# Two layers: differential attention and convolution, then gated-delta and forgetting attention

A Trainium2 kernel in raw Bass, and a series of changes to it. Each change is traced through the code, then its result is given.

The sync engine streams 197 weight tiles of 1024 columns through two `raw` slots. For each tile the scalar engine writes a rounded high half into one of four `wring` slots, and a subtraction on the vector or GpSimd engine writes the low half, so that `product` forms each matmul from three partial products in PSUM. `hi_ready` and `lo_ready` count per ring slot, with `slot_round(t)` as the value that means tile t, while `tile_used` and `evacuated` count consumed tiles and drained banks. In the first layer the scalar, vector and tensor engines walk the same list from `even_order()`, each acting on the kinds it knows. Semaphores order the shared buffers `hbuf`, `sqb`, `pbuf`, `wbuf` and `ub`, also between instructions of one engine.

## The inputs

The reference program's inputs, by name, type and shape:

~~~text
x: float32 [1, 512, 1024]
mix_norm_w: float32 [2, 1024]
ffn_norm_w: float32 [2, 1024]
final_norm_w: float32 [1024]
w_in_even: float32 [1, 1024, 2560]
conv_w: float32 [1, 31, 512]
conv_b: float32 [1, 512]
conv_ln_w: float32 [1, 512]
conv_ln_b: float32 [1, 512]
lambda_q1: float32 [1, 64]
lambda_k1: float32 [1, 64]
lambda_q2: float32 [1, 64]
lambda_k2: float32 [1, 64]
diff_subln_w: float32 [1, 128]
gdn_conv_w: float32 [1, 4, 1536]
w_in_odd: float32 [1, 1024, 3596]
gdn_a_log: float32 [1, 4]
gdn_dt_bias: float32 [1, 4]
gdn_norm_w: float32 [1, 128]
fox_forget_bias: float32 [1, 4]
w_out: float32 [2, 1024, 1024]
w_gate: float32 [2, 1024, 2816]
w_up: float32 [2, 1024, 2816]
w_down: float32 [2, 2816, 1024]
~~~

## The kernel

This version passes the check below. Parts that the changes do not touch are left out, as marked.

~~~python
import math
import numpy as np
import concourse.bass as bass
from concourse import mybir
P = 128
S = 512
D = 1024
NB = S // P
KD = D // P
FF = 2816
KF = FF // P
H = 4
TAPS, GTAPS = 31, 4
TILE = 1024
BIG = -1.0e30
T_IN0 = 0
T_OUT0 = T_IN0 + 20
T_GU0 = T_OUT0 + KD
T_DN0 = T_GU0 + 2 * KF
T_IN1 = T_DN0 + KF
T_OUT1 = T_IN1 + 29
T_GU1 = T_OUT1 + KD
T_DN1 = T_GU1 + 2 * KF
N_TILES = T_DN1 + KF
# ... lines 25 to 29 left out
E_OUT1 = E_IN1 + 28
E_GU1 = E_OUT1 + KD
E_DN1 = E_GU1 + 2 * KF
HEAD_TILE = 4
RING = 4
HI_AFTER = (1, 3, 5, 7)
RAW = 2
LATE = KF % RING
V_NORM = 0
V_CONVW = 40
V_CONVB = V_CONVW + 4 * TAPS + 4
V_LNW = V_CONVB + 4
V_LNB = V_LNW + 4
V_SUBLN = V_LNB + 4
V_GCONV = V_SUBLN + 1
V_GNORM = V_GCONV + 12 * GTAPS
V_LAM = V_GNORM + 1
V_STACK = V_LAM + 4
N_VEC = V_STACK + 32
OUT_DVE = 5
GROUPS, SHIFTS, TAP_STEPS = 4, 4, 8
REPLICATE_AFTER = (13, 19, 23, 25)
UNROLLED = 28
PAD, REP = TAPS - 1, S + 4 * TAP_STEPS - 4
LAG = 6
FILL_STEPS = 75
FOX_RATE = 1.5
NORM_EVERY = 2
LEVELS = [1, 2, 4, 8, 16, 32, 64]
def odd_tile(e):
    return T_IN1 + e + (1 if e >= HEAD_TILE else 0)
PE_STEPS, ACT_STEPS, DVE_STEPS, POOL_STEPS = 25, 17, 18, 3
STEP_T0, STEP_Z1, STEP_W, STEP_V, STEP_O, STEP_S = 3, 4, 21, 22, 23, 24
SLOTS = (("g", 0, 0), ("g", 0, 1), ("q", 2), ("q", 3), ("g", 1, 0), ("g", 1, 1), ("q", 4), ("q", 5), ("c", 0), ("g", 2, 0), ("g", 2, 1),
         ("q", 6), ("q", 7), ("c", 1), ("g", 3, 0), ("g", 3, 1), ("c", 2), ("c", 3))
HEAD_SLOTS = (("q", 0), ("q", 1))
QK_TILE_1 = T_IN0 + 5
def slot_tile(n):
    return T_IN0 + 6 + n - sum(s[0] == "c" for s in SLOTS[:n])
def even_order():
    order = []
    for j in range(4):
        order += [("cw", j), ("norm", 0), ("v", j)] if j == 3 else [("v", j), ("cw", j)]
    order.append(("v_evac", 0))
    order += [("qk", (0, part)) for part in range(4)] + [("qk_evac", 0)]
    order += [("qk", (1, 0)), ("qk", (1, 1)), ("rope", 0), ("qk", (1, 2)), ("qk", (1, 3)), ("qk_evac", 1)]
    for n, slot in enumerate(SLOTS):
        kind = slot[0]
        last = SLOTS[n - 1] if n else ("q", 1)
        after = [[], [], [], []]
        if last[0] == "q":
            after[0].append(("rope", last[1]))
        if last[0] == "g" and last[2] == 1:
            after[0].append(("gate", last[1]))
        if 3 <= n < 17:
            after[1].append(("diff_t", n - 3))
        if 2 <= n < 17:
            after[1].append(("diff_w", n - 2))
        if last[0] != "c":
            after[1].append(("lo", QK_TILE_1 + RING if not n else slot_tile(n - 1) + RING))
        if 1 <= n < 17:
            after[2].append(("diff_s", n - 1))
            after[3].append(("diff_m", n - 1))
        if n in (6, 10, 14):
            after[2].append(("diff_v", (n - 6) // 4))
        if n == 16:
            after[3] += [("sub_sum", 0), ("sub_ms", 0), ("sub_root", 0)]
        if n == 17:
            after[0] += [("diff_t", 14), ("diff_w", 15), ("sub_rec", 0), ("sub_bc", 0)]
            after[1] += [("sub_mul", 0), ("sub_bc", 1), ("sub_hi", 0)]
            after[2] += [("diff_t", 15), ("sub_mul", 1), ("sub_lo", 0), ("sub_hi", 1), ("sub_bc", 2)]
            after[3] += [("diff_v", 3), ("sub_mul", 2), ("sub_hi", 2), ("sub_lo", 1)]
        for part in range(4):
            if kind == "c":
                order.append(("conv", (slot[1], part)))
            elif kind == "q":
                order.append(("qk", (slot[1], part)))
            else:
                order.append(("val_gate", (n, part)))
            order += after[part]
        order.append({"c": ("conv_evac", slot[1]), "q": ("qk_evac", slot[1]), "g": ("gate_evac", n)}[kind])
    order += [("sub_lo", 2), ("sub_sum", 1), ("ln_sum", 0), ("sub_ms", 1), ("sub_root", 1), ("sub_rec", 1), ("out_heads", (0, 0, 3)),
              ("sub_bc", 3)]
    order += [("ln_centre", c) for c in range(4)]
    order += [("sub_mul", 3), ("sub_hi", 3), ("sub_lo", 3), ("out_heads", (1, 0, 3)), ("out_heads", (2, 0, 3)), ("ln_var_sum", 0), ("out_heads", (3, 0, 3)), ("ln_var", 0), ("ln_root", 0),
              ("ln_rec", 0), ("out_heads", (0, 3, 4)), ("out_heads", (1, 3, 4)), ("ln_bc", 0), ("out_heads", (2, 3, 4)), ("out_heads", (3, 3, 4))]
    for c in range(4):
        order += [("ln_scale", c), ("conv_silu", c)]
        if c:
            order.append(("conv_lo", c - 1))
    return order + [("conv_lo", 3)]
def fox_order():
    order = [("fox_cb", 0), ("fox_s", 0), ("fox_s", 1), ("fox_m", 0), ("fox_m", 1)]
    for u in range(H * NB):
        h, i = u // NB, u % NB
        if i == 1 and h < H - 1:
            order.append(("fox_cb", h + 1))
        if u + 2 < H * NB:
            order.append(("fox_s", u + 2))
        order += [("fox_p", u), ("fox_t", u)]
        if u + 2 < H * NB:
            order.append(("fox_m", u + 2))
        if i == 0 and h:
            order.append(("fox_v", h - 1))
    return order + [("fox_v", H - 1)]
def odd_order():
    def tile(e):
        return [("tile", (e, part)) for part in range(4)] + [("evac", e)]
# ... lines 138 to 166 left out
LAMBDA_INIT = 0.8 - 0.6 * math.exp(-0.3 * 0)
# ... lines 168 to 193 left out
def build(nc, x_d, w_d, vec_d, row_d, const_d, rope_d, out_d):
    f32, f32r, i32, bf16 = mybir.dt.float32, mybir.dt.float32r, mybir.dt.int32, mybir.dt.bfloat16
    ALU, ACT, AX = mybir.AluOpType, mybir.ActivationFunctionType, mybir.AxisListType
    DH = 128
    SC_FOX = float(DH) ** -0.5
    SC_DIFF = 0.125
    size = {f32: 4, f32r: 4, bf16: 2}
    def at(name, shape, dt, offset):
        t = nc.alloc_sbuf_tensor_at(name, [P] + list(shape), dt, offset=offset)
        return t, offset + (int(np.prod(shape)) * size[dt] + 31) // 32 * 32
# ... lines 204 to 221 left out
    TOP = 229344
# ... lines 223 to 299 left out
    PS = nc.alloc_psum_tensor("PS", [P, 8, S], f32)
# ... lines 301 to 303 left out
    def over_heads(ap):
        return ap.unsqueeze(1).broadcast_to([P, H, P])
    def per_head(ap):
        return ap.unsqueeze(2).broadcast_to([P, H, P])
    def blk(b):
        return slice(b * P, (b + 1) * P)
    def hd(ps_bank):
        return PS[:, ps_bank].rearrange("p (h c) -> p h c", h=H)
    def vcol(n):
        return vec[:, n:n + 1]
    def conv_bank(c):
        return 2 + SLOTS.index(("c", c)) % 2
    sems = {}
    def sem(name):
        if name not in sems:
            sems[name] = nc.alloc_semaphore(name)
        return sems[name]
    def slot_round(t):
        return t // RING + 1
    x_loaded = [sem(f"x_loaded{n}") for n in range(4)]
# ... lines 324 to 336 left out
    UNITS = [(h, i) for h in range(H) for i in range(NB)]
    FINAL = 4
    QK_BANK = [4, 5] + [2 + n % 2 for n, s in enumerate(SLOTS) if s[0] == "q"]
    QK_TILE = [T_IN0 + 4, T_IN0 + 5] + [slot_tile(n) for n, s in enumerate(SLOTS) if s[0] == "q"]
    DIFF_T, DIFF_V = 0, 1
    SUB_BANK, SUB_STAT = (5, 4, 5, 7), (4, 6)
    LN_MEAN, LN_VAR, LN_BC = 4, 5, 4
    SUB_COLS = ((0, 12), (12, 16))
    FOX_T, FOX_V = 2, 3
    block = nc.Block()
    block.__enter__()
    @block.sync
    def _(sp):
        def load_x(n):
            sp.dma_start(xT[:, 2 * n:2 * n + 2], x_d[:, 2 * n:2 * n + 2]).then_inc(x_loaded[n], 16)
        sp.dma_start(vec[:], vec_d).then_inc(vec_loaded, 16)
        load_x(0)
        sp.dma_start(raw[:, 0], w_d[0]).then_inc(raw_loaded[0], 16)
        load_x(1)
        sp.dma_start(raw[:, 1], w_d[1]).then_inc(raw_loaded[1], 16)
        for n in range(2, 4):
            load_x(n)
        sp.dma_start(consts[:, 0:3].rearrange("p a b -> p (a b)"), const_d[:, 0:3 * P]).then_inc(const_loaded, 16)
        sp.dma_start(rowv[0:1, :], row_d).then_inc(small_loaded, 16)
        def replicate(c):
            sp.wait_ge(sem("gated"), c + 1)
            if c in (1, 2):
                sp.wait_ge(sem("conv_mm"), c)
            elif c == 3:
                sp.wait_ge(tile_used, T_OUT0)
            dst = reps3 if c == 3 else reps
            for sh in range(SHIFTS):
                for g in range(GROUPS):
                    sp.dma_start(dst[32 * sh:32 * sh + 32, g], ub[c % 2][32 * g:32 * g + 32, sh:sh + REP]).then_inc(sem(f"replicated{c}"), 16)
        for t in range(RAW, UNROLLED):
            sp.wait_ge(hi_ready[(t - RAW) % RING], slot_round(t - RAW))
            sp.wait_ge(lo_ready[(t - RAW) % RING], slot_round(t - RAW))
            sp.dma_start(raw[:, t % RAW], w_d[t]).then_inc(raw_loaded[t % RAW], 16)
            if t == RING - 1:
                sp.dma_start(rope[:], rope_d).then_inc(rope_loaded, 16)
                sp.dma_start(consts[:, 3:].rearrange("p a b -> p (a b)"), const_d[:, 3 * P:]).then_inc(sem("masks_loaded"), 16)
            if t in REPLICATE_AFTER:
                replicate(REPLICATE_AFTER.index(t))
        with sp.Fori(UNROLLED // RING, N_TILES // RING) as r:
            for j in range(RING):
                behind = (j - RAW) % RING
                done = r if j < RAW else r + 1
                sp.wait_ge(hi_ready[behind], done)
                sp.wait_ge(lo_ready[behind], done)
                src = w_d[bass.ds(r * RING + j, 1)].rearrange("a p c -> (a p) c")
                sp.dma_start(raw[:, j % RAW], src).then_inc(raw_loaded[j % RAW], 16)
        for t in range(N_TILES // RING * RING, N_TILES):
            sp.wait_ge(hi_ready[(t - RAW) % RING], slot_round(t - RAW))
            sp.wait_ge(lo_ready[(t - RAW) % RING], slot_round(t - RAW))
            sp.dma_start(raw[:, t % RAW], w_d[t]).then_inc(raw_loaded[t % RAW], 16)
        for n in (0, 1, 5, 2, 3, 6, 4, 7):
            if n < OUT_DVE:
                sp.wait_ge(sem("out_ready"), n + 1)
            else:
                sp.wait_ge(sem("out_ready_pool"), n - OUT_DVE + 1)
            sp.dma_start(out_d[:, n], outT[:, n]).then_inc(out_done, 16)
        sp.wait_ge(out_done, 16 * KD)
    @block.gpsimd
    def _(pool):
        def lo(t):
            pool.wait_ge(hi_ready[t % RING], slot_round(t))
            if t >= RING:
                pool.wait_ge(tile_used, t - RING + 1)
            nc.gpsimd.tensor_tensor(wring[:, t % RING, 1], raw[:, t % RAW], wring[:, t % RING, 0].bitcast(f32),
                                    ALU.subtract).then_inc(lo_ready[t % RING], 1)
        def add_squares(s, n):
            if n == 0:
# ... lines 409 to 463 left out
    def _(act):
        def hi(t):
            act.wait_ge(raw_loaded[t % RAW], 16 * (t // RAW + 1))
            if t >= RING:
                act.wait_ge(tile_used, t - RING + 1)
            nc.scalar.activation(wring[:, t % RING, 0], raw[:, t % RAW], ACT.Copy).then_inc(hi_ready[t % RING], 1)
        def feed(s, n):
            if s < FINAL:
# ... lines 472 to 480 left out
        def norm_root(s):
            act.wait_ge(norm_ms, s + 1)
            nc.scalar.activation(nst[:], nst[:], ACT.Sqrt).then_inc(norm_sqrt, 1)
        def ffn(s, tg, eg, last):
            g0 = KF * s
            with act.Fori(0, KF // 2) as r:
                for c in range(2):
# ... lines 488 to 490 left out
                    for u in range(2):
                        j = 2 * c + u
                        t = tg + RING + j
                        if u:
                            act.wait_ge(sem("ffn_mul"), done)
                            nc.scalar.activation(AA[:, bass.ds(r * 2 + c, 1), 0].rearrange("p a b -> p (a b)"),
                                                 ubuf[:, c], ACT.Copy).then_inc(sem("ffn_hi"), 1)
                        act.wait_ge(raw_loaded[t % RAW], r * (16 * RING // RAW) + 16 * (t // RAW + 1))
                        act.wait_ge(tile_used, r * RING + (t - RING + 1))
                        nc.scalar.activation(wring[:, t % RING, 0], raw[:, t % RAW], ACT.Copy).then_inc(hi_ready[t % RING], 1)
            td = tg + 2 * KF
            whole = KF // RING - (1 if last else 0)
            with act.Fori(0, whole) as r:
                for j in range(RING):
                    t = td + RING + j
                    act.wait_ge(raw_loaded[t % RAW], r * (16 * RING // RAW) + 16 * (t // RAW + 1))
                    act.wait_ge(tile_used, r * RING + (t - RING + 1))
                    nc.scalar.activation(wring[:, t % RING, 0], raw[:, t % RAW], ACT.Copy).then_inc(hi_ready[t % RING], 1)
            for t in range(td + RING + whole * RING, td + KF + (0 if last else RING - LATE)):
                hi(t)
# ... lines 511 to 514 left out
        def diff_exp(u):
            n = (u % NB + 1) * P
            for m in range(2):
                act.wait_ge(sem("diff_max"), u + 1)
                if u >= 2 and m == 0:
                    act.wait_ge(sem("diff_w"), u - 1)
                nc.scalar.activation(pbuf[:, u % 2, m, 0:n], PS[:, 4 + 2 * (u % 2) + m, 0:n], ACT.Exp,
                                     bias=amax[:, u % 2, m:m + 1],
                                     accum_out=asum[:, u % 2, m:m + 1]).then_inc(sem("diff_exp"), 1)
        def wt_copy(u, sem_t, sem_c, dst, bank, sem_pv):
            h, i = UNITS[u]
            act.wait_ge(sem(sem_t), u + 1)
            if h >= 2 and i == 0:
                act.wait_ge(sem(sem_pv), h - 1)
            nc.scalar.activation(dst[:, h % 2, 0:i + 1, blk(i)],
                                 PS[:, bank, 0:(i + 1) * P].rearrange("p (j c) -> p j c", c=P),
                                 ACT.Copy).then_inc(sem(sem_c), 1)
        for kind, a in even_order():
            if kind == "qk" and a == (0, 0):
                act.wait_ge(sem("masks_loaded"), 16)
                nc.scalar.activation(mask16[:, 0], ident, ACT.Copy).then_inc(sem("mask16"), 1)
                nc.scalar.activation(mask16[:, 1], cmask, ACT.Copy).then_inc(sem("mask16"), 1)
            if kind == "v":
                hi(a + RING)
            elif kind == "norm":
                norm_root(0)
            elif kind == "v_evac":
                act.wait_ge(sem("lam_sum"), 1)
                nc.scalar.activation(lam[:, 4:6], PS[:, 6, 0:2], ACT.Exp).then_inc(sem("lam_exp"), 1)
            elif kind == "qk_evac":
                hi(QK_TILE[a] + RING)
            elif kind == "gate_evac":
                c, m = SLOTS[a][1:]
                hi(slot_tile(a) + RING)
                if m:
                    act.wait_ge(evacuated, slot_tile(a) + 1)
                    nc.scalar.activation(sqb[:, c % 2], sqb[:, c % 2], ACT.Sigmoid).then_inc(sem("gate_sig"), 1)
            elif kind == "conv_evac":
                act.wait_ge(sem("conv_mm"), a + 1)
                nc.scalar.activation(cacc[:, a], PS[:, conv_bank(a)], ACT.Identity, bias=vcol(V_CONVB + a)).then_inc(sem("conv_done"), 1)
            elif kind == "diff_m":
                diff_exp(a)
            elif kind == "diff_t":
                wt_copy(a, "diff_t", "diff_wt", WT, DIFF_T, "diff_pv")
            elif kind == "diff_v":
                act.wait_ge(sem("diff_pv"), a + 1)
                nc.scalar.activation(oT[:, a], PS[:, DIFF_V], ACT.Copy)
                nc.scalar.activation(osq[:, a], PS[:, DIFF_V], ACT.Square).then_inc(sem("diff_osq"), 1)
            elif kind == "ln_centre":
                act.wait_ge(sem("ln_centred"), a + 1)
                nc.scalar.activation(lnsq[:, a], cacc[:, a], ACT.Square).then_inc(sem("ln_sq"), 1)
            elif kind == "ln_root":
                act.wait_ge(sem("ln_var"), 1)
                nc.scalar.activation(lst[:, 4:8], lst[:, 4:8], ACT.Sqrt).then_inc(sem("ln_root"), 1)
            elif kind == "conv_silu":
                act.wait_ge(sem("ln_scaled"), a + 1)
                nc.scalar.activation(ytmp[:, a], cacc[:, a], ACT.Silu, bias=vcol(V_LNB + a),
                                     scale=vcol(V_LNW + a)).then_inc(sem("y_tmp"), 1)
                act.wait_ge(sem("y_tmp"), a + 1)
# ... lines 574 to 594 left out
        def tok_copy(m):
            act.wait_ge(sem("tok_t"), m + 1)
            nc.scalar.activation((ktok, vtok)[m // 4][:, :, m % 4], PS[:, 4 + m % 2].rearrange("p (b c) -> p b c", b=NB),
                                 ACT.Copy).then_inc(sem("tok_ready"), 1)
        for e in range(12):
# ... lines 600 to 615 left out
            dst = (qT[:, h], kT[:, h], sqb[:, e % 2])[e // 4]
            nc.scalar.activation(dst, hbuf[:, e % 2], ACT.Silu).then_inc(sem("gsilu"), 1)
            if e < 8:
                act.wait_ge(sem("gsilu"), e + 1)
                if e >= 2:
                    act.wait_ge(sem("l2_mm"), e - 1)
                nc.scalar.activation(sqb[:, e % 2], dst, ACT.Square).then_inc(sem("gsq"), 1)
            if e == 6:
                act.wait_ge(sem("gate_args"), 1)
# ... lines 625 to 634 left out
        def gdn(i, k):
            st, j = i % 2, i // 2
            X, Y = 4 + 2 * st, 5 + 2 * st
            Zb, Tb, Rb = gbufs[st][0], gbufs[st][1], gbufs[st][2]
            def run(pe_step, out, bank, func=ACT.Copy, **kw):
                act.wait_ge(gdn_mm[st], j * PE_STEPS + pe_step + 1)
                nc.scalar.activation(out, hd(bank), func, **kw).then_inc(gdn_act[st], 1)
# ... lines 642 to 660 left out
        def fox_exp(u):
            n = (u % NB + 1) * P
            act.wait_ge(sem("fox_min"), u + 1)
            if u >= 2:
                act.wait_ge(sem("fox_t"), u - 1)
            nc.scalar.activation(fbuf[:, u % 2, 0:n], tbuf[:, u % 2, 0:n], ACT.Exp, bias=amax[:, 0, u % 2:u % 2 + 1],
                                 scale=-1.0, accum_out=asum[:, 0, u % 2:u % 2 + 1]).then_inc(sem("fox_exp"), 1)
# ... lines 668 to 711 left out
    def _(dve):
        V = nc.vector
        seq = [0]
        def link(ins):
            seq[0] += 1
            ins.then_inc(dchain, 1)
            dve.wait_ge(dchain, seq[0])
        def feed_mul_(s, n):
            if n >= 2:
                dve.wait_ge(h_ready, KD * s + n - 1)
            V.tensor_scalar(hbuf[:, n % 2], xT[:, n], vcol(V_NORM + KD * s + n), None, ALU.mult).then_inc(feed_mul, 1)
        def feed_lo(s, n):
            dve.wait_ge(feed_hi, KD * s + n + 1)
            V.tensor_tensor(HH[:, n, 1], hbuf[:, n % 2], HH[:, n, 0].bitcast(f32), ALU.subtract).then_inc(h_ready, 1)
        def norm_finish(s, bank):
            dve.wait_ge(norm_sum, s + 1)
            V.tensor_scalar(nst[:], PS[:, bank, 0:NB], 1.0 / D, 1e-6, ALU.mult, ALU.add).then_inc(norm_ms, 1)
            dve.wait_ge(norm_sqrt, s + 1)
            V.reciprocal(rtok[:], nst[:]).then_inc(norm_tok, 1)
            dve.wait_ge(norm_bc, s + 1)
            V.tensor_copy(rstd[:], PS[:, bank]).then_inc(norm_rstd, 1)
            dve.wait_ge(norm_rstd, s + 1)
        def residual(n, e, bank):
            V.tensor_tensor(xT[:, n], xT[:, n], PS[:, bank], ALU.add).then_inc(evacuated, 1)
            dve.wait_ge(evacuated, e + 1)
        def ffn(s, tg, eg, last):
            with dve.Fori(0, KF // 2) as r:
                for c in range(2):
                    cnt = r * 2 + (KF * s + c + 1)
                    for u, buf in enumerate((gbuf, ubuf)):
                        dve.wait_ge(tile_used, r * RING + (tg + 2 * c + u + 1))
                        V.tensor_tensor(buf[:, c], PS[:, 2 * c + u], rstd[:], ALU.mult).then_inc(evacuated, 1)
                    dve.wait_ge(evacuated, r * RING + (eg + 2 * c + 2))
                    for u in range(2):
                        j = 2 * c + u
                        t = tg + RING + j
                        if u == 0:
                            dve.wait_ge(sem("gate_silu"), cnt)
                            V.tensor_tensor(ubuf[:, c], gbuf[:, c], ubuf[:, c], ALU.mult).then_inc(sem("ffn_mul"), 1)
                        dve.wait_ge(hi_ready[t % RING], r + slot_round(t))
                        V.tensor_tensor(wring[:, t % RING, 1], raw[:, t % RAW], wring[:, t % RING, 0].bitcast(f32),
                                        ALU.subtract).then_inc(lo_ready[t % RING], 1)
                        if u == 0:
                            dve.wait_ge(sem("ffn_hi"), cnt)
# ... lines 756 to 760 left out
            with dve.Fori(0, whole) as r:
                for j in range(RING):
                    t = td + RING + j
                    dve.wait_ge(hi_ready[t % RING], r + slot_round(t))
                    V.tensor_tensor(wring[:, t % RING, 1], raw[:, t % RAW], wring[:, t % RING, 0].bitcast(f32),
                                    ALU.subtract).then_inc(lo_ready[t % RING], 1)
            for t in range(td + RING + whole * RING, td + KF + (0 if last else RING - LATE)):
                lo(t)
        def lo(t):
            dve.wait_ge(hi_ready[t % RING], slot_round(t))
            V.tensor_tensor(wring[:, t % RING, 1], raw[:, t % RAW], wring[:, t % RING, 0].bitcast(f32),
                            ALU.subtract).then_inc(lo_ready[t % RING], 1)
        def down(s, td, e0):
            for n in range(KD):
                if n < KD - 1:
                    dve.wait_ge(down_done, (s // 2 - 1) * (KD - 1) + n + 1)
                else:
                    dve.wait_ge(tile_used, td + KF)
                residual(n, e0 + n, n)
                if s < FINAL:
# ... lines 781 to 785 left out
        def out_proj(s, t0, e0):
            for n in range(KD):
                dve.wait_ge(tile_used, t0 + n + 1)
                residual(n, e0 + n, (e0 + n) % 4)
                feed_mul_(s, n)
# ... lines 791 to 808 left out
        def rope_finish(j):
            dve.wait_ge(rope_loaded, 16)
            dve.wait_ge(sem("rope_mm"), j + 1)
            dst = qk[:, j // 2 + 4 * (j % 2)]
            V.tensor_tensor(dst, hbuf[:, j % 2], rope[:, 0:S], ALU.mult)
            V.tensor_tensor(sqb[:, j % 2], PS[:, QK_BANK[j]], rope[:, S:2 * S], ALU.mult).then_inc(sem("rope_sin"), 1)
            dve.wait_ge(sem("rope_sin"), j + 1)
            V.tensor_tensor(dst, dst, sqb[:, j % 2], ALU.add).then_inc(sem("qk_ready"), 1)
        def diff_max(u):
            n = (u % NB + 1) * P
            dve.wait_ge(sem("diff_s"), u + 1)
            bank = 4 + 2 * (u % 2)
            V.tensor_reduce(amax[:, u % 2], PS[:, bank:bank + 2, 0:n], AX.X, ALU.max, negate=True).then_inc(sem("diff_max"), 1)
        def diff_combine(u):
# ... lines 823 to 827 left out
            if u >= 2:
                dve.wait_ge(sem("diff_t"), u - 1)
            V.scalar_tensor_tensor(wbuf[:, u % 2, 0:n], pbuf[:, u % 2, 1, 0:n], arec[:, u % 2, 1:2],
                                   pbuf[:, u % 2, 0, 0:n], ALU.mult, ALU.add).then_inc(sem("diff_w"), 1)
        def y_lo(k, chunk, src):
            dve.wait_ge(sem("y_hi"), k)
            V.tensor_tensor(AA[:, chunk, 1], src, AA[:, chunk, 0].bitcast(f32), ALU.subtract).then_inc(y_ready, 1)
        def filter_weights(c):
            some = slice(GROUPS * TAP_STEPS * c, GROUPS * TAP_STEPS * (c + 1))
            n = GROUPS * TAP_STEPS
            w = vec[:, V_CONVW + some.start:V_CONVW + some.stop]
            V.tensor_tensor(cw[:, some], vec[:, V_STACK:V_STACK + 32].unsqueeze(1).broadcast_to([P, n, 32]),
                            w.unsqueeze(2).broadcast_to([P, n, 32]), ALU.mult).then_inc(sem("filter"), 1)
        for kind, a in even_order():
            if kind == "v":
                lo(a + RING)
            elif kind == "cw":
                filter_weights(a)
            elif kind == "norm":
                norm_finish(0, 7)
            elif kind == "v_evac":
                dve.wait_ge(sem("lam_exp"), 1)
                link(V.tensor_tensor(lam[:, 6:7], lam[:, 5:6], lam[:, 4:5], ALU.subtract))
                link(V.tensor_scalar(lam[:, 7:8], lam[:, 6:7], -LAMBDA_INIT, None, ALU.add))
                dve.wait_ge(tile_used, 4)
                for b in range(NB):
                    V.tensor_scalar(vtk[:, b], PS[:, b], rtok[:, b:b + 1], None, ALU.mult).then_inc(evacuated, 1)
            elif kind == "qk_evac":
                dve.wait_ge(tile_used, QK_TILE[a] + 1)
                if a >= 2:
                    dve.wait_ge(sem("gated"), {2: 1, 3: 1, 4: 2, 5: 2, 6: 3, 7: 3}[a])
                    dve.wait_ge(sem("qk_ready"), a - 1)
                V.scalar_tensor_tensor(hbuf[:, a % 2], PS[:, QK_BANK[a]], 1.0 if a % 2 else SC_DIFF, rstd[:],
                                       ALU.mult, ALU.mult).then_inc(evacuated, 1)
                if a == 0:
                    lo(QK_TILE[a] + RING)
            elif kind == "lo":
                lo(a)
            elif kind == "gate_evac":
                c, m = SLOTS[a][1:]
                dve.wait_ge(tile_used, slot_tile(a) + 1)
                if c:
                    dve.wait_ge(sem("gated"), c)
                dve.wait_ge(sem("qk_ready"), (2, 4, 6, 8)[c])
                V.tensor_tensor((hbuf, sqb)[m][:, c % 2], PS[:, 2 + a % 2], rstd[:], ALU.mult).then_inc(evacuated, 1)
            elif kind == "gate":
                dve.wait_ge(sem("gate_sig"), a + 1)
                if a < 2:
                    dve.wait_ge(sem("pad_zero"), 4)
                else:
                    dve.wait_ge(sem(f"replicated{a - 2}"), 16 * SHIFTS * GROUPS)
                V.tensor_tensor(ub[a % 2][:, PAD:PAD + S], hbuf[:, a % 2], sqb[:, a % 2], ALU.mult).then_inc(sem("gated"), 1)
            elif kind == "rope":
                rope_finish(a)
            elif kind == "diff_m":
                diff_max(a)
            elif kind == "diff_w":
                diff_combine(a)
            elif kind == "ln_centre":
                dve.wait_ge(sem("ln_mean_mm"), 1)
                V.scalar_tensor_tensor(cacc[:, a], PS[:, LN_MEAN], -1.0 / 512, cacc[:, a], ALU.mult, ALU.add).then_inc(sem("ln_centred"), 1)
            elif kind == "ln_var":
                dve.wait_ge(sem("ln_var_mm"), 1)
                V.tensor_scalar(lst[:, 4:8], PS[:, LN_VAR, 0:4], 1.0 / 512, 1e-5, ALU.mult, ALU.add).then_inc(sem("ln_var"), 1)
            elif kind == "ln_rec":
                dve.wait_ge(sem("ln_root"), 1)
                V.reciprocal(lst[:, 4:8], lst[:, 4:8]).then_inc(sem("ln_rstd"), 1)
            elif kind == "ln_scale":
# ... lines 896 to 930 left out
        def gates_2():
            dve.wait_ge(sem("gate_exp"), 3)
            V.tensor_scalar(e8[:], e8[:], 1.0, None, ALU.add).then_inc(sem("gate_one"), 1)
            link(V.tensor_scalar(beta[:], beta[:], 1.0, None, ALU.add))
            link(V.reciprocal(beta[:], beta[:]))
        def gates_3():
            dve.wait_ge(sem("gate_ln"), 1)
            link(V.scalar_tensor_tensor(sp8[:], z8[:], 0.0, e8[:], ALU.max, ALU.add))
            link(V.scalar_tensor_tensor(gtok[:], sp8[:, :, 0:4], -1.0, expa[:].unsqueeze(1).broadcast_to([P, NB, 4]),
                                        ALU.mult, ALU.mult))
            V.tensor_scalar(lftok[:], sp8[:, :, 4:8], -1.0, None, ALU.mult).then_inc(sem("g_ready"), 1)
        def gates_4():
            dve.wait_ge(sem("g_mm"), 1)
            link(V.tensor_copy(gcum[:].rearrange("p a b c -> p (a b c)"), PS[:, 6, 0:48]))
            V.tensor_tensor(gexp[:, 1], gcum[:, 1], gcum[:, 0], ALU.subtract)
            V.tensor_copy(gexp[:, 0], gcum[:, 0])
            V.tensor_copy(gexp[:, 2], gcum[:, 1]).then_inc(sem("g_sums"), 1)
        dve.wait_ge(sem("cin_zero"), 1)
        for e in range(12):
            bank = e % 4
            dve.wait_ge(tile_used, odd_tile(e) + 1)
            if e:
                dve.wait_ge(sem("gconv_done"), e)
# ... lines 954 to 965 left out
            if e == HEAD_TILE:
                dve.wait_ge(tile_used, T_IN1 + HEAD_TILE + 1)
                V.tensor_tensor(hrow[0:12, :], PS[0:12, 6], rstd[0:12, :], ALU.mult).then_inc(sem("head_rows"), 1)
            if e == 6:
# ... lines 970 to 976 left out
        def gdn(i, k):
            st, j = i % 2, i // 2
            X, Y = 4 + 2 * st, 5 + 2 * st
# ... lines 980 to 983 left out
            def product(step):
                dve.wait_ge(gdn_mm[st], j * PE_STEPS + step + 1)
# ... lines 986 to 1029 left out
        def fox_scale(u):
            n = (u % NB + 1) * P
            dve.wait_ge(sem("fox_exp"), u + 1)
            link(V.reciprocal(arec[:, 0, u % 2:u % 2 + 1], asum[:, 0, u % 2:u % 2 + 1]))
            V.tensor_scalar(fbuf[:, u % 2, 0:n], fbuf[:, u % 2, 0:n], arec[:, 0, u % 2:u % 2 + 1], None, ALU.mult).then_inc(sem("fox_p"), 1)
        def odd_evac(e):
            dve.wait_ge(tile_used, odd_tile(e) + 1)
            if e < 20:
                dst = qd[:, e - 12] if e < 16 else kd[:, e - 16]
                V.scalar_tensor_tensor(dst, PS[:, e % 4], SC_FOX if e < 16 else 1.0, rstd[:], ALU.mult, ALU.mult).then_inc(evacuated, 1)
            elif e == 23:
                for c in range(NB):
# ... lines 1042 to 1096 left out
    def _(pe):
        def mm(out, lhsT, rhs, start=True, stop=True):
            return nc.tensor.matmul(out, lhsT, rhs, start=start, stop=stop)
        def product(out, w, x, start, stop):
            mm(out, w[0], x[0], start, False)
            mm(out, w[0], x[1], False, False)
            return mm(out, w[1], x[0], False, stop)
        def wpair(slot, cols):
            return wring[:, slot, 0, cols], wring[:, slot, 1, cols]
        def arrived(t):
            pe.wait_ge(hi_ready[t % RING], slot_round(t))
            pe.wait_ge(lo_ready[t % RING], slot_round(t))
        def stationary(t, e, src, feed=None):
            arrived(t)
            if e >= 4:
                pe.wait_ge(evacuated, e - 3)
            for k in range(KD):
                if feed is not None:
                    pe.wait_ge(h_ready, feed + k + 1)
                last = product(PS[:, e % 4], wpair(t % RING, blk(k)), (src[:, k, 0], src[:, k, 1]), k == 0, k == KD - 1)
            last.then_inc(tile_used, 1)
        def moving(t0, j, e0):
            arrived(t0 + j)
            for m in range(2):
                k = 2 * j + m
                w = wpair((t0 + j) % RING, slice(m * S, (m + 1) * S))
                for b in range(NB):
                    if k == 0:
                        pe.wait_ge(evacuated, e0 + b - 3)
                    last = product(PS[:, (e0 + b) % 4], (HH[:, k, 0, blk(b)], HH[:, k, 1, blk(b)]), w, k == 0, k == KD - 1)
            last.then_inc(tile_used, 1)
        def token_sum(out, src):
            return mm(out, src, ones[:, 0:1])
        def spread(out, col):
            return mm(out, col.to_broadcast([P, P]), ident)
        def norm_stats(s, bank):
            pe.wait_ge(ssq_done, 7 * (s + 1))
            for b in range(NB):
                last = token_sum(PS[:, bank, b:b + 1], ssq[:, blk(b)])
            last.then_inc(norm_sum, 1)
        def norm_spread(s, bank):
            pe.wait_ge(norm_tok, s + 1)
            for b in range(NB):
                last = spread(PS[:, bank, blk(b)], rtok[:, b:b + 1])
            last.then_inc(norm_bc, 1)
# ... lines 1142 to 1154 left out
        def transpose_w(u, src, bank):
            h, i = UNITS[u]
            for j in range(i + 1):
                last = nc.tensor.transpose(PS[:, bank, blk(j)], src[:, u % 2, blk(j)], ident)
            return last
        def weighted_values(h, wt, v, bank):
            for j in range(NB):
                last = mm(PS[:, bank, j * P:S], v[:, j, blk(h)], wt[:, h % 2, j, j * P:S], j == 0, j == NB - 1)
            return last
        def bank_free(n):
# ... lines 1165 to 1168 left out
            if before[0] == "g":
                pe.wait_ge(evacuated, slot_tile(n - 2) + 1)
            elif before[0] == "q":
                pe.wait_ge(sem("rope_sin"), before[1] + 1)
            else:
                pe.wait_ge(sem("conv_done"), before[1] + 1)
        def tile_part(t, bank, part):
            for k in (2 * part, 2 * part + 1):
                last = product(PS[:, bank], wpair(t % RING, blk(k)), (HH[:, k, 0], HH[:, k, 1]), k == 0, k == KD - 1)
            if part == 3:
                last.then_inc(tile_used, 1)
        for kind, a in even_order():
            if kind == "v":
# ... lines 1182 to 1185 left out
                for k in (2 * a, 2 * a + 1):
                    w = wpair((T_IN0 + a) % RING, slice(k % 2 * S, (k % 2 + 1) * S))
                    pe.wait_ge(h_ready, k + 1)
                    for b in range(NB):
                        last = product(PS[:, b], (HH[:, k, 0, blk(b)], HH[:, k, 1, blk(b)]), w, k == 0, k == KD - 1)
                last.then_inc(tile_used, 1)
                if a == 3:
                    norm_spread(0, 7)
# ... lines 1194 to 1208 left out
            elif kind == "conv":
                c, part = a
                if part == 0:
                    bank_free(SLOTS.index(("c", c)))
                    pe.wait_ge(sem("filter"), c + 1)
                    pe.wait_ge(sem(f"replicated{c}"), 16 * SHIFTS * GROUPS)
                src = reps3 if c == 3 else reps
                for r in (2 * part, 2 * part + 1):
# ... lines 1217 to 1219 left out
                if part == 3:
                    last.then_inc(sem("conv_mm"), 1)
            elif kind == "rope":
                pe.wait_ge(rope_loaded, 16)
                pe.wait_ge(evacuated, QK_TILE[a] + 1)
                mm(PS[:, QK_BANK[a]], rope[:, 2 * S:], hbuf[:, a % 2]).then_inc(sem("rope_mm"), 1)
            elif kind == "diff_s":
                if a == 0:
                    pe.wait_ge(sem("mask16"), 2)
                if a % NB == 0:
                    pe.wait_ge(sem("qk_ready"), 2 * (a // NB) + 2)
                diff_scores(a)
            elif kind == "diff_t":
                pe.wait_ge(sem("diff_w"), a + 1)
                if a:
                    pe.wait_ge(sem("diff_wt"), a)
                transpose_w(a, wbuf, DIFF_T).then_inc(sem("diff_t"), 1)
            elif kind == "diff_v":
                pe.wait_ge(sem("diff_wt"), NB * (a + 1))
# ... lines 1239 to 1285 left out
        for k in range(4, KD):
            pe.wait_ge(y_ready, k + 1)
            for n in range(RING):
                last = product(PS[:, n], wpair((T_OUT0 + n) % RING, blk((k + 4) % KD)), (AA[:, k, 0], AA[:, k, 1]), False, k == KD - 1)
                if k == KD - 1:
                    last.then_inc(tile_used, 1)
        for n in range(RING, KD):
            arrived(T_OUT0 + n)
            pe.wait_ge(evacuated, E_OUT0 + n - 3)
            for k in range(KD):
                last = product(PS[:, n % 4], wpair((T_OUT0 + n) % RING, blk((k + 4) % KD)), (AA[:, k, 0], AA[:, k, 1]), k == 0, k == KD - 1)
            last.then_inc(tile_used, 1)
        def out_proj(t0, e0, slots, ready):
            def part(n, some):
                for k in some:
                    if n == 0 or k == slots[-1]:
                        pe.wait_ge(*ready(k))
                    last = product(PS[:, (e0 + n) % 4], wpair((t0 + n) % RING, blk((k + 4) % KD)), (AA[:, k, 0], AA[:, k, 1]),
                                   k == slots[0], k == slots[-1])
                if k == slots[-1]:
                    last.then_inc(tile_used, 1)
            for n in range(2):
                arrived(t0 + n)
# ... lines 1309 to 1316 left out
        def ffn(s, tg, eg, norm):
# ... lines 1318 to 1323 left out
            with pe.Fori(1, KF // 2) as r:
                for j in range(RING):
                    t = tg + j
                    slot = t % RING
                    pe.wait_ge(hi_ready[slot], r + slot_round(t))
                    pe.wait_ge(lo_ready[slot], r + slot_round(t))
                    pe.wait_ge(evacuated, r * RING + (eg + j - 3))
                    for k in range(KD):
                        last = product(PS[:, j], wpair(slot, blk(k)), (HH[:, k, 0], HH[:, k, 1]), k == 0, k == KD - 1)
                    last.then_inc(tile_used, 1)
            td = tg + 2 * KF
            pe.wait_ge(evacuated, eg + 2 * KF)
            for k in range(RING):
                arrived(td + k)
                pe.wait_ge(sem("ffn_lo"), KF * s + k + 1)
                for n in range(KD):
                    last = product(PS[:, n], wpair((td + k) % RING, blk(n)), (AA[:, k, 0], AA[:, k, 1]), k == 0, False)
                last.then_inc(tile_used, 1)
            with pe.Fori(1, KF // RING) as r:
                for j in range(RING):
                    t = td + j
                    pe.wait_ge(hi_ready[t % RING], r + slot_round(t))
                    pe.wait_ge(lo_ready[t % RING], r + slot_round(t))
                    pe.wait_ge(sem("ffn_lo"), r * RING + (KF * s + j + 1))
                    a = [AA[:, bass.ds(r * RING + j, 1), m].rearrange("p a b -> p (a b)") for m in range(2)]
# ... lines 1349 to 1363 left out
        def tok_transpose(m):
            pe.wait_ge(sem("gsilu"), m + 5)
            if m >= 2:
                pe.wait_ge(sem("tok_ready"), m - 1)
            src = kT[:, m] if m < H else sqb[:, m % 2]
            for b in range(NB):
                last = nc.tensor.transpose(PS[:, 4 + m % 2, blk(b)], src[:, blk(b)], ident)
            last.then_inc(sem("tok_t"), 1)
# ... lines 1372 to 1406 left out
        def heads(out_bank, lhs, rhs):
            for h in range(H):
                last = mm(PS[:, out_bank, blk(h)], lhs(h), rhs(h))
            return last
        def gdn(i, k):
            st, j = i % 2, i // 2
            X, Y = 4 + 2 * st, 5 + 2 * st
            decay, kbT, R, NT, qkT, qe = gbufs[st]
            Z, T, wT, vn, kbe = decay, kbT, kbT, decay, NT
            def dve_done(n):
                pe.wait_ge(gdn_dve[st], j * DVE_STEPS + n)
            def act_done(n):
                pe.wait_ge(gdn_act[st], j * ACT_STEPS + n)
# ... lines 1420 to 1485 left out
        def fox_scores(u):
            h, i = UNITS[u]
            n = (i + 1) * P
            if u >= 2:
                pe.wait_ge(sem("fox_min"), u - 1)
            mm(PS[:, u % 2, 0:n], qd[:, h, blk(i)], kd[:, h, 0:n], True, False)
            mm(PS[:, u % 2, blk(i)], mask16[:, 0], mask16[:, 1], False, True).then_inc(sem("fox_s"), 1)
# ... lines 1493 to 1540 left out
def kernel(x, mix_norm_w, ffn_norm_w, final_norm_w, w_in_even, conv_w, conv_b, conv_ln_w, conv_ln_b,
# ... lines 1542 to 1546 left out
    def chunks(w):
        k, n = w.shape
        return w.reshape(k // P, P, n // P, P).transpose(2, 1, 0, 3).reshape(n // P, P, k // P * P)
    def movers(w):
        return w.reshape(4, 2, P, S).transpose(0, 2, 1, 3).reshape(4, P, 2 * S)
    def ffn_tiles(l):
        gu = np.stack([chunks(f(w_gate)[l]), chunks(f(w_up)[l])], axis=1)
        return [gu.reshape(2 * KF, P, TILE), f(w_down)[l].reshape(KF, P, TILE)]
# ... lines 1555 to 1566 left out
    def cols(v):
        v = f(v)
        v = v.reshape(v.shape[0] // P, P, -1)
        return v.transpose(1, 0, 2).reshape(P, -1)
# ... lines 1571 to 1577 left out
    vecs = np.ascontiguousarray(np.concatenate(
        norms + [taps, cols(f(conv_b)[0]), cols(f(conv_ln_w)[0]), cols(f(conv_ln_b)[0]),
                 cols(f(diff_subln_w)[0]), cols(f(gdn_conv_w)[0].T), cols(f(gdn_norm_w)[0]), lams, np.tile(np.eye(32, dtype=np.float32), (SHIFTS, 1))], axis=1))
# ... lines 1581 to 1588 left out
    args = [nc.dram_tensor(n, a.shape, f32, kind="ExternalInput").ap() for n, a in arrays.items()]
    out = nc.dram_tensor("out_t", (P, KD, S), f32, kind="ExternalOutput").ap()
# ... lines 1591 to 1595 left out
~~~

## The check

Each version is built for the chip and then run in the instruction-level simulator with its race detector on. The run must end, and the outputs must be finite and agree with the reference within bounds. A version can fail by a data race (a PSUM bank conflict among them), a semaphore race, a deadlock, NaN or inf, wrong values, a read of memory that it has not written, or a refusal by the build. The simulator fills memory that was never written with NaN and refuses most reads of bytes that still belong to an earlier tile.

## Change 1, to the kernel above

This one passes the check and is taken as given; some later changes start from it.

~~~diff
--- before.py
+++ after.py
@@ -549,6 +549,16 @@
                 if m:
                     act.wait_ge(evacuated, slot_tile(a) + 1)
                     nc.scalar.activation(sqb[:, c % 2], sqb[:, c % 2], ACT.Sigmoid).then_inc(sem("gate_sig"), 1)
+            elif kind == "rep":
+                act.wait_ge(sem("gated"), a + 1)
+                if a in (1, 2):
+                    act.wait_ge(sem("conv_mm"), a)
+                elif a == 3:
+                    act.wait_ge(tile_used, T_OUT0)
+                dst = reps3 if a == 3 else reps
+                for sh in range(SHIFTS):
+                    for g in range(GROUPS):
+                        act.dma_start(dst[32 * sh:32 * sh + 32, g], ub[a % 2][32 * g:32 * g + 32, sh:sh + REP]).then_inc(sem(f"replicated{a}"), 16)
             elif kind == "conv_evac":
                 act.wait_ge(sem("conv_mm"), a + 1)
                 nc.scalar.activation(cacc[:, a], PS[:, conv_bank(a)], ACT.Identity, bias=vcol(V_CONVB + a)).then_inc(sem("conv_done"), 1)
~~~

## Change 2, on top of change 1

~~~diff
--- before.py
+++ after.py
@@ -93,12 +93,14 @@
         if n in (6, 10, 14):
             after[2].append(("diff_v", (n - 6) // 4))
         if n == 16:
-            after[3] += [("sub_sum", 0), ("sub_ms", 0), ("sub_root", 0)]
+            after[3] += [("diff_w", 14), ("sub_sum", 0), ("sub_ms", 0), ("sub_root", 0)]
         if n == 17:
-            after[0] += [("diff_t", 14), ("diff_w", 15), ("sub_rec", 0), ("sub_bc", 0)]
-            after[1] += [("sub_mul", 0), ("sub_bc", 1), ("sub_hi", 0)]
-            after[2] += [("diff_t", 15), ("sub_mul", 1), ("sub_lo", 0), ("sub_hi", 1), ("sub_bc", 2)]
-            after[3] += [("diff_v", 3), ("sub_mul", 2), ("sub_hi", 2), ("sub_lo", 1)]
+            after[0] += [("diff_t", 14), ("sub_rec", 0), ("diff_w", 15), ("sub_bc", 0)]
+            after[1] += [("sub_mul", 0), ("diff_t", 15), ("sub_bc", 1), ("sub_hi", 0)]
+            after[2] += [("diff_v", 3), ("sub_mul", 1), ("sub_lo", 0), ("sub_hi", 1), ("sub_bc", 2)]
+            after[3] += [("sub_sum", 1), ("sub_ms", 1), ("sub_root", 1), ("sub_rec", 1), ("sub_mul", 2), ("sub_hi", 2), ("sub_lo", 1)]
+        if 3 <= n < 17:
+            order.append(("diff_w", n - 3))
         for part in range(4):
             if kind == "c":
                 order.append(("conv", (slot[1], part)))
@@ -108,10 +110,9 @@
                 order.append(("val_gate", (n, part)))
             order += after[part]
         order.append({"c": ("conv_evac", slot[1]), "q": ("qk_evac", slot[1]), "g": ("gate_evac", n)}[kind])
-    order += [("sub_lo", 2), ("sub_sum", 1), ("ln_sum", 0), ("sub_ms", 1), ("sub_root", 1), ("sub_rec", 1), ("out_heads", (0, 0, 3)),
-              ("sub_bc", 3)]
+    order += [("sub_bc", 3), ("sub_lo", 2), ("out_heads", (0, 0, 3)), ("sub_mul", 3), ("sub_hi", 3), ("ln_sum", 0), ("sub_lo", 3)]
     order += [("ln_centre", c) for c in range(4)]
-    order += [("sub_mul", 3), ("sub_hi", 3), ("sub_lo", 3), ("out_heads", (1, 0, 3)), ("out_heads", (2, 0, 3)), ("ln_var_sum", 0), ("out_heads", (3, 0, 3)), ("ln_var", 0), ("ln_root", 0),
+    order += [("out_heads", (1, 0, 3)), ("out_heads", (2, 0, 3)), ("ln_var_sum", 0), ("out_heads", (3, 0, 3)), ("ln_var", 0), ("ln_root", 0),
               ("ln_rec", 0), ("out_heads", (0, 3, 4)), ("out_heads", (1, 3, 4)), ("ln_bc", 0), ("out_heads", (2, 3, 4)), ("out_heads", (3, 3, 4))]
     for c in range(4):
         order += [("ln_scale", c), ("conv_silu", c)]
~~~

The change adds "diff_w" entries to even_order(), and moves the last "diff_t", "diff_v", "sub_*" and "ln_sum" entries to other positions. Two things are to be checked: whether each unit's diff_w is emitted once, so that waits on the diff_w semaphore mean that unit's wbuf, and whether the moved sub_* and ln_sum steps find their banks in SUB_BANK, SUB_STAT and LN_MEAN free.

The old line appends `("diff_w", n - 2)` for slots 2 to 16, and the new one appends `("diff_w", n - 3)` at the head of slots 3 to 16. Unit 0 is emitted in slot 2 and again at the head of slot 3. Between them the vector engine meets `("lo", 11)`, `("diff_m", 1)` and `("qk_evac", 2)`, whose waits are on `hi_ready`, `diff_s`, `tile_used`, `gated` and `qk_ready`.

The first pass ends in a `scalar_tensor_tensor` that reads `arec[:, 0, 1:2]`, writes `wbuf[:, 0]` and posts `diff_w`. None of those waits is on that post, and the printed `diff_t` wait applies only to `u >= 2`. The second `diff_combine(0)` refills `arec[:, 0]`, in the left-out lines that open it, behind a read that was never waited for, which is a data race.

The count is a second fault, felt later: two passes over unit 0 and one over unit 1 bring `diff_w` to 3, so `("diff_t", 2)` in slot 5 may transpose `wbuf[:, 0]` before unit 2 is combined. The bank question is not reached, since `("sub_sum", 0)` stands in slot 16.

Verdict: it fails with a data race.

Result: the version failed with a data race.

~~~text
RaceCondition: Single-core race (core 0)
WRITE(arec_69) without proper synchronization with prior op READ(arec_69) which is DVE instruction #58, but this WRITE is only synchronized with DVE instructions through #57.
Prior Instruction I-1817 : DVE TensorScalarPtr wait:S[dve_chain]>=5 out=[dt.float32@wbuf_95_set:[[1024, 128], [1, 128]]] in=[dt.float32@pbuf_94_set+512:[[2048, 128], [1, 128]], dt.float32@arec_69_set+1:[[4, 128], [1, 1]], dt.float32@pbuf_94_set:[[2048, 128], [1, 128]]] op0=AluOpType.mult reverse0=False op1=AluOpType.add reverse1=False apply_transpose=False is_tensor_scalar_addr=False is_scalar_tensor_tensor=True is_tensor_tensor_scan=False negate_second_output=False  update:S[diff_w]++1
[cut]
~~~

## Change 3, on top of change 1

This one passes the check and is taken as given; later changes start from it.

~~~diff
--- before.py
+++ after.py
@@ -48,8 +48,6 @@
 N_VEC = V_STACK + 32
 OUT_DVE = 5
 GROUPS, SHIFTS, TAP_STEPS = 4, 4, 8
-REPLICATE_AFTER = (13, 19, 23, 25)
-UNROLLED = 28
 PAD, REP = TAPS - 1, S + 4 * TAP_STEPS - 4
 LAG = 6
 FILL_STEPS = 75
@@ -81,24 +79,26 @@
             after[0].append(("rope", last[1]))
         if last[0] == "g" and last[2] == 1:
             after[0].append(("gate", last[1]))
+            if last[1] in (0, 3):
+                after[0].append(("rep", last[1]))
+        if last[0] == "c" and last[1] < 2:
+            after[0].append(("rep", last[1] + 1))
         if 3 <= n < 17:
             after[1].append(("diff_t", n - 3))
-        if 2 <= n < 17:
-            after[1].append(("diff_w", n - 2))
-        if last[0] != "c":
-            after[1].append(("lo", QK_TILE_1 + RING if not n else slot_tile(n - 1) + RING))
         if 1 <= n < 17:
             after[2].append(("diff_s", n - 1))
             after[3].append(("diff_m", n - 1))
         if n in (6, 10, 14):
             after[2].append(("diff_v", (n - 6) // 4))
         if n == 16:
-            after[3] += [("sub_sum", 0), ("sub_ms", 0), ("sub_root", 0)]
+            after[3] += [("diff_w", 14), ("sub_sum", 0), ("sub_ms", 0), ("sub_root", 0)]
         if n == 17:
-            after[0] += [("diff_t", 14), ("diff_w", 15), ("sub_rec", 0), ("sub_bc", 0)]
-            after[1] += [("sub_mul", 0), ("sub_bc", 1), ("sub_hi", 0)]
-            after[2] += [("diff_t", 15), ("sub_mul", 1), ("sub_lo", 0), ("sub_hi", 1), ("sub_bc", 2)]
-            after[3] += [("diff_v", 3), ("sub_mul", 2), ("sub_hi", 2), ("sub_lo", 1)]
+            after[0] += [("diff_t", 14), ("sub_rec", 0), ("diff_w", 15), ("sub_bc", 0)]
+            after[1] += [("sub_mul", 0), ("diff_t", 15), ("sub_bc", 1), ("sub_hi", 0)]
+            after[2] += [("diff_v", 3), ("sub_mul", 1), ("sub_lo", 0), ("sub_hi", 1), ("sub_bc", 2)]
+            after[3] += [("sub_sum", 1), ("sub_ms", 1), ("sub_root", 1), ("sub_rec", 1), ("sub_mul", 2), ("sub_hi", 2), ("sub_lo", 1)]
+        if 3 <= n < 17:
+            order.append(("diff_w", n - 3))
         for part in range(4):
             if kind == "c":
                 order.append(("conv", (slot[1], part)))
@@ -108,10 +108,9 @@
                 order.append(("val_gate", (n, part)))
             order += after[part]
         order.append({"c": ("conv_evac", slot[1]), "q": ("qk_evac", slot[1]), "g": ("gate_evac", n)}[kind])
-    order += [("sub_lo", 2), ("sub_sum", 1), ("ln_sum", 0), ("sub_ms", 1), ("sub_root", 1), ("sub_rec", 1), ("out_heads", (0, 0, 3)),
-              ("sub_bc", 3)]
+    order += [("sub_bc", 3), ("sub_lo", 2), ("out_heads", (0, 0, 3)), ("sub_mul", 3), ("sub_hi", 3), ("ln_sum", 0), ("sub_lo", 3)]
     order += [("ln_centre", c) for c in range(4)]
-    order += [("sub_mul", 3), ("sub_hi", 3), ("sub_lo", 3), ("out_heads", (1, 0, 3)), ("out_heads", (2, 0, 3)), ("ln_var_sum", 0), ("out_heads", (3, 0, 3)), ("ln_var", 0), ("ln_root", 0),
+    order += [("out_heads", (1, 0, 3)), ("out_heads", (2, 0, 3)), ("ln_var_sum", 0), ("out_heads", (3, 0, 3)), ("ln_var", 0), ("ln_root", 0),
               ("ln_rec", 0), ("out_heads", (0, 3, 4)), ("out_heads", (1, 3, 4)), ("ln_bc", 0), ("out_heads", (2, 3, 4)), ("out_heads", (3, 3, 4))]
     for c in range(4):
         order += [("ln_scale", c), ("conv_silu", c)]
@@ -358,26 +357,13 @@
             load_x(n)
         sp.dma_start(consts[:, 0:3].rearrange("p a b -> p (a b)"), const_d[:, 0:3 * P]).then_inc(const_loaded, 16)
         sp.dma_start(rowv[0:1, :], row_d).then_inc(small_loaded, 16)
-        def replicate(c):
-            sp.wait_ge(sem("gated"), c + 1)
-            if c in (1, 2):
-                sp.wait_ge(sem("conv_mm"), c)
-            elif c == 3:
-                sp.wait_ge(tile_used, T_OUT0)
-            dst = reps3 if c == 3 else reps
-            for sh in range(SHIFTS):
-                for g in range(GROUPS):
-                    sp.dma_start(dst[32 * sh:32 * sh + 32, g], ub[c % 2][32 * g:32 * g + 32, sh:sh + REP]).then_inc(sem(f"replicated{c}"), 16)
-        for t in range(RAW, UNROLLED):
-            sp.wait_ge(hi_ready[(t - RAW) % RING], slot_round(t - RAW))
-            sp.wait_ge(lo_ready[(t - RAW) % RING], slot_round(t - RAW))
+        for t in range(RAW, RING):
+            sp.wait_ge(hi_ready[t - RAW], 1)
+            sp.wait_ge(lo_ready[t - RAW], 1)
             sp.dma_start(raw[:, t % RAW], w_d[t]).then_inc(raw_loaded[t % RAW], 16)
-            if t == RING - 1:
-                sp.dma_start(rope[:], rope_d).then_inc(rope_loaded, 16)
-                sp.dma_start(consts[:, 3:].rearrange("p a b -> p (a b)"), const_d[:, 3 * P:]).then_inc(sem("masks_loaded"), 16)
-            if t in REPLICATE_AFTER:
-                replicate(REPLICATE_AFTER.index(t))
-        with sp.Fori(UNROLLED // RING, N_TILES // RING) as r:
+        sp.dma_start(rope[:], rope_d).then_inc(rope_loaded, 16)
+        sp.dma_start(consts[:, 3:].rearrange("p a b -> p (a b)"), const_d[:, 3 * P:]).then_inc(sem("masks_loaded"), 16)
+        with sp.Fori(1, N_TILES // RING) as r:
             for j in range(RING):
                 behind = (j - RAW) % RING
                 done = r if j < RAW else r + 1
@@ -869,10 +855,7 @@
                     dve.wait_ge(sem("qk_ready"), a - 1)
                 V.scalar_tensor_tensor(hbuf[:, a % 2], PS[:, QK_BANK[a]], 1.0 if a % 2 else SC_DIFF, rstd[:],
                                        ALU.mult, ALU.mult).then_inc(evacuated, 1)
-                if a == 0:
-                    lo(QK_TILE[a] + RING)
-            elif kind == "lo":
-                lo(a)
+                lo(QK_TILE[a] + RING)
             elif kind == "gate_evac":
                 c, m = SLOTS[a][1:]
                 dve.wait_ge(tile_used, slot_tile(a) + 1)
@@ -880,6 +863,7 @@
                     dve.wait_ge(sem("gated"), c)
                 dve.wait_ge(sem("qk_ready"), (2, 4, 6, 8)[c])
                 V.tensor_tensor((hbuf, sqb)[m][:, c % 2], PS[:, 2 + a % 2], rstd[:], ALU.mult).then_inc(evacuated, 1)
+                lo(slot_tile(a) + RING)
             elif kind == "gate":
                 dve.wait_ge(sem("gate_sig"), a + 1)
                 if a < 2:
~~~

## Change 4, on top of change 3

~~~diff
--- before.py
+++ after.py
@@ -61,7 +61,6 @@
 SLOTS = (("g", 0, 0), ("g", 0, 1), ("q", 2), ("q", 3), ("g", 1, 0), ("g", 1, 1), ("q", 4), ("q", 5), ("c", 0), ("g", 2, 0), ("g", 2, 1),
          ("q", 6), ("q", 7), ("c", 1), ("g", 3, 0), ("g", 3, 1), ("c", 2), ("c", 3))
 HEAD_SLOTS = (("q", 0), ("q", 1))
-QK_TILE_1 = T_IN0 + 5
 def slot_tile(n):
     return T_IN0 + 6 + n - sum(s[0] == "c" for s in SLOTS[:n])
 def even_order():
@@ -850,18 +849,12 @@
                     V.tensor_scalar(vtk[:, b], PS[:, b], rtok[:, b:b + 1], None, ALU.mult).then_inc(evacuated, 1)
             elif kind == "qk_evac":
                 dve.wait_ge(tile_used, QK_TILE[a] + 1)
-                if a >= 2:
-                    dve.wait_ge(sem("gated"), {2: 1, 3: 1, 4: 2, 5: 2, 6: 3, 7: 3}[a])
-                    dve.wait_ge(sem("qk_ready"), a - 1)
                 V.scalar_tensor_tensor(hbuf[:, a % 2], PS[:, QK_BANK[a]], 1.0 if a % 2 else SC_DIFF, rstd[:],
                                        ALU.mult, ALU.mult).then_inc(evacuated, 1)
                 lo(QK_TILE[a] + RING)
             elif kind == "gate_evac":
                 c, m = SLOTS[a][1:]
                 dve.wait_ge(tile_used, slot_tile(a) + 1)
-                if c:
-                    dve.wait_ge(sem("gated"), c)
-                dve.wait_ge(sem("qk_ready"), (2, 4, 6, 8)[c])
                 V.tensor_tensor((hbuf, sqb)[m][:, c % 2], PS[:, 2 + a % 2], rstd[:], ALU.mult).then_inc(evacuated, 1)
                 lo(slot_tile(a) + RING)
             elif kind == "gate":
~~~

The change removes the vector engine's waits on gated and qk_ready before both the qk and the gate evacuations, and deletes QK_TILE_1. Two things are to be checked: whether every earlier reader and writer of hbuf[:, a % 2] is ordered before qk_evac overwrites it, and whether the same holds for hbuf and sqb[:, c % 2] at gate_evac, through the waits that remain.

In slot 2 the list places `("gate", 0)` after part 0, `("diff_m", 1)` after part 3, and then `("qk_evac", 2)`. Gate 0 reads `hbuf[:, 0]` and `sqb[:, 0]` on the vector engine and posts `gated`. `qk_evac` 2 writes `hbuf[:, 0]`. Its remaining wait is `tile_used` 9, posted by matmuls of tile 8 that read `wring` and `HH`, with `evacuated` 7 freeing their bank. `diff_max(1)` waits on `diff_s`. None of these depends on `gated`, so the write is unordered behind gate 0's read of `hbuf`, and that is a data race.

The VectorE page of the Trainium skill measures that one intervening vector operation clears even a same-engine read after write. `diff_max(1)` intervenes, so by that measurement this pair is unlikely to harm a chip, though the page did not measure a write after a read; the check asks for a semaphore.

At `gate_evac` the order survives. For c = 2, `rope_finish(2)` waits in slot 3 for `rope_sin` 3, posted by a vector instruction later than gate 0, and `("diff_s", 8)` makes the tensor engine wait for `qk_ready` 6 before `tile_used` 15.

Verdict: it fails with a data race.

Result: the version failed with a data race.

~~~text
RaceCondition: Single-core race (core 0)
WRITE(hbuf_54) without proper synchronization with prior op READ(hbuf_54) which is DVE instruction #55, but this WRITE is only synchronized with DVE instructions through #53.
Prior Instruction I-1737 : DVE TensorTensor wait:S[pad_zero]>=4 out=[dt.float32@ub0_96_set+30:[[544, 128], [1, 512]]] in=[dt.float32@hbuf_54_set:[[1024, 128], [1, 512]], dt.float32@sqb_55_set:[[1024, 128], [1, 512]]] op=AluOpType.mult  update:S[gated]++1
[cut]
~~~

## Change 5, on top of change 3

~~~diff
--- before.py
+++ after.py
@@ -61,7 +61,6 @@
 SLOTS = (("g", 0, 0), ("g", 0, 1), ("q", 2), ("q", 3), ("g", 1, 0), ("g", 1, 1), ("q", 4), ("q", 5), ("c", 0), ("g", 2, 0), ("g", 2, 1),
          ("q", 6), ("q", 7), ("c", 1), ("g", 3, 0), ("g", 3, 1), ("c", 2), ("c", 3))
 HEAD_SLOTS = (("q", 0), ("q", 1))
-QK_TILE_1 = T_IN0 + 5
 def slot_tile(n):
     return T_IN0 + 6 + n - sum(s[0] == "c" for s in SLOTS[:n])
 def even_order():
@@ -859,9 +858,6 @@
             elif kind == "gate_evac":
                 c, m = SLOTS[a][1:]
                 dve.wait_ge(tile_used, slot_tile(a) + 1)
-                if c:
-                    dve.wait_ge(sem("gated"), c)
-                dve.wait_ge(sem("qk_ready"), (2, 4, 6, 8)[c])
                 V.tensor_tensor((hbuf, sqb)[m][:, c % 2], PS[:, 2 + a % 2], rstd[:], ALU.mult).then_inc(evacuated, 1)
                 lo(slot_tile(a) + RING)
             elif kind == "gate":
~~~

The change removes the vector engine's waits on gated and qk_ready before the gate evacuation, keeps those before the qk evacuation, and deletes QK_TILE_1. Two things are to be checked: whether the remaining waits order every earlier access to hbuf and sqb[:, c % 2] before gate_evac writes them, and whether no remaining code reads QK_TILE_1.

`hbuf[:, c % 2]` last fed a rope step. `rope_finish` waits on `rope_mm` for the tensor engine's read, and on `rope_sin`, posted by a vector instruction after its own read. Ropes 0, 3, 4 and 7 stand before `gate_evac` 0, 4, 9 and 14, so those writes come after the reads. `sqb[:, c % 2]` is read by the add that posts `qk_ready`. `diff_s` 0, 4, 8 and 12 wait for `qk_ready` 2, 4, 6 and 8 in slots 1, 5, 9 and 13, after part 2. `gate_evac` 1, 5, 10 and 15 wait for `tile_used` 8, 12, 16 and 20, each posted by matmuls behind those waits.

Gate c - 2 also read both buffers. The kept waits in `qk_evac` 2 and 4 require `gated` 1 and 2 in slots 2 and 6, before c = 2 and c = 3 write. Each gate itself waited on `gate_sig`, which covers the scalar engine's sigmoid.

`QK_TILE_1` served the `"lo"` entry that the version it starts from no longer appends. `qk_evac` takes its tile from `QK_TILE[a] + RING`, so the name is not needed.

Verdict: it passes the check.

Result: the version passed the check.
